# A change to a kernel

A Trainium2 kernel in raw Bass. Each change is traced through the code before it is run; then its result is given, and at the end why.

## The inputs

From the reference program:

~~~python
D_MODEL = 1024
BATCH = 1
SEQ = 1024
DEPTH = 2
EPS = 1e-5
ATTN_HEADS = 8
ATTN_KV_HEADS = 2
HEAD_DIM = 64
WINDOW = 128
ATTN_BLOCK = 128
ATTN_WIDTH = ATTN_HEADS * HEAD_DIM
KV_WIDTH = ATTN_KV_HEADS * HEAD_DIM
POOL_WINDOWS = (2, 4, 8, 16)
POOL_GROUPS = 4
POOL_WIDTH = D_MODEL // 2
POOL_GROUP_DIM = POOL_WIDTH // POOL_GROUPS
AP_IN = ATTN_WIDTH + 2 * KV_WIDTH + POOL_WIDTH
AP_OUT = ATTN_WIDTH + POOL_WIDTH
SSD_INNER = 2 * D_MODEL
SSD_HEAD_DIM = 64
SSD_HEADS = SSD_INNER // SSD_HEAD_DIM
SSD_GROUPS = 4
SSD_STATE = 128
SSD_CONV = 4
SSD_CHUNK = 128
SSD_CONV_DIM = SSD_INNER + 2 * SSD_GROUPS * SSD_STATE
SSD_IN = 2 * SSD_INNER + 2 * SSD_GROUPS * SSD_STATE + SSD_HEADS
FFN_HIDDEN = -(-8 * D_MODEL // (3 * 256)) * 256
N_EVEN = (DEPTH + 1) // 2
N_ODD = DEPTH // 2
kernel_name = "hybrid_swa_sink_pool_ssd_trunk"
_drawn_inputs = setup_inputs
def setup_inputs(seed: int = 0) -> dict:
    key = jax.random.key(seed)
    ks = jax.random.split(key, 24)
    f32 = jnp.float32
    def nrm(k, shape, scale):
        return jax.random.normal(k, shape, f32) * scale
    x = jax.random.normal(ks[0], (BATCH, SEQ, D_MODEL), f32)
    mix_norm_w = 1.0 + nrm(ks[1], (DEPTH, D_MODEL), 0.1)
    ap_w_in = nrm(ks[2], (N_EVEN, D_MODEL, AP_IN), D_MODEL ** -0.5)
    ap_sinks = nrm(ks[3], (N_EVEN, ATTN_HEADS), 0.5)
    pool_w = nrm(ks[4], (N_EVEN, POOL_GROUPS, POOL_GROUP_DIM, POOL_GROUP_DIM), POOL_GROUP_DIM ** -0.5)
    pool_scale = 1.0 + nrm(ks[5], (N_EVEN, POOL_WIDTH), 0.1)
    ap_w_out = nrm(ks[6], (N_EVEN, AP_OUT, D_MODEL), AP_OUT ** -0.5)
    ssd_w_in = nrm(ks[7], (N_ODD, D_MODEL, SSD_IN), D_MODEL ** -0.5)
    ssd_conv_w = nrm(ks[8], (N_ODD, SSD_CONV, SSD_CONV_DIM), SSD_CONV ** -0.5)
    ssd_conv_b = nrm(ks[9], (N_ODD, SSD_CONV_DIM), 0.02)
    dt0 = jnp.exp(jax.random.uniform(ks[10], (N_ODD, SSD_HEADS), f32, math.log(1e-3), math.log(1e-1)))
    ssd_dt_bias = dt0 + jnp.log(-jnp.expm1(-dt0))
    ssd_A_log = jnp.log(jax.random.uniform(ks[11], (N_ODD, SSD_HEADS), f32, 1.0, 16.0))
    ssd_D = 1.0 + nrm(ks[12], (N_ODD, SSD_HEADS), 0.1)
    ssd_norm_w = 1.0 + nrm(ks[13], (N_ODD, SSD_INNER), 0.1)
    ssd_w_out = nrm(ks[14], (N_ODD, SSD_INNER, D_MODEL), SSD_INNER ** -0.5)
    ffn_norm_w = 1.0 + nrm(ks[15], (DEPTH, D_MODEL), 0.1)
    w_gate = nrm(ks[16], (DEPTH, D_MODEL, FFN_HIDDEN), D_MODEL ** -0.5)
    w_up = nrm(ks[17], (DEPTH, D_MODEL, FFN_HIDDEN), D_MODEL ** -0.5)
    w_down = nrm(ks[18], (DEPTH, FFN_HIDDEN, D_MODEL), FFN_HIDDEN ** -0.5)
    final_norm_w = 1.0 + nrm(ks[19], (D_MODEL,), 0.1)
    return {"x": x, "mix_norm_w": mix_norm_w, "ap_w_in": ap_w_in, "ap_sinks": ap_sinks,
            "pool_w": pool_w, "pool_scale": pool_scale, "ap_w_out": ap_w_out,
            "ssd_w_in": ssd_w_in, "ssd_conv_w": ssd_conv_w, "ssd_conv_b": ssd_conv_b,
            "ssd_dt_bias": ssd_dt_bias, "ssd_A_log": ssd_A_log, "ssd_D": ssd_D,
            "ssd_norm_w": ssd_norm_w, "ssd_w_out": ssd_w_out, "ffn_norm_w": ffn_norm_w,
            "w_gate": w_gate, "w_up": w_up, "w_down": w_down, "final_norm_w": final_norm_w}
def setup_inputs(seed=0):
    import zlib
    import numpy as np
    out = dict(_drawn_inputs(seed))
    spreads = {}
    factors = {'ap_sinks': 8.0, 'ssd_conv_b': 2.99}
    for name, (base, spread) in spreads.items():
        noise = np.random.default_rng([zlib.crc32(name.encode()), seed]).standard_normal(out[name].shape)
        drawn = base * np.exp(spread * noise) if base else spread * noise
        out[name] = __import__('jax').numpy.asarray(drawn.astype(out[name].dtype))
    for name, factor in factors.items():
        out[name] = (out[name] * factor).astype(out[name].dtype)
    return out
~~~

## The kernel

This version passes the check below. Parts that the changes do not touch are left out, as marked.

~~~python
from contextlib import ExitStack
import concourse.bass as bass
from concourse import mybir
F32 = mybir.dt.float32
F32R = mybir.dt.float32r
ALU = mybir.AluOpType
ACT = mybir.ActivationFunctionType
AX_X = mybir.AxisListType.X
P = 128
EPS = 1e-5
NEG = -1e30
WINDOWS = (2, 4, 8, 16)
# ... lines 13 to 22 left out
    def count(self, name, more=0):
        v = self.n[name] + more
        return v if self.i is None or not self.per.get(name) else self.i * self.per[name] + v
    def add(self, name, k=1):
        self.n[name] += k
# ... lines 28 to 35 left out
class Order:
    def __init__(self, names):
        self.at = {name: i + 1 for i, name in enumerate(names)}
        assert len(self.at) == len(names)
        self.total, self.seen = len(names), 0
    def count(self, layer, *name):
        return layer * self.total + self.at[name]
    def step(self, layer, *name):
        self.seen += 1
        assert self.seen == self.count(layer, *name), (self.seen, layer, name)
LATE_SUM = {5: "T1", 6: "T2", 7: "T3", 4: "T4"}
FIRST_PAIR = ("M1g", "M2g", "M1u", "M2u", "M5g", "M6g", "M3g", "M7g", "M5u", "M6u", "M4g", "M3u", "M7u")
TILE_ORDER = (0, 1, 2, 4, 3, 5, 6, 7)
NEXT_PAIR = ("M2g", "M5g", "M6g", "M3g", "M7g", "M1u", "M4g", "M2u", "M5u", "M6u", "M3u", "M7u")
def trunk(nc, x, mix_norm_w, ap_w_in, ap_sinks, pool_w, pool_scale, ap_w_out, ssd_w_in, ssd_conv_w,
          ssd_conv_b, ssd_dt_bias, ssd_A_log, ssd_D, ssd_norm_w, ssd_w_out, ffn_norm_w, w_gate, w_up,
          w_down, final_norm_w, out):
    S, DM = x.shape[1], x.shape[2]
    NT = S // P
    NK = DM // P
# ... lines 56 to 62 left out
    SH = ssd_D.shape[1]
# ... lines 64 to 84 left out
    with ExitStack() as ctx:
        def sb(name, shape, dt=F32):
            return ctx.enter_context(nc.sbuf_tensor(name, shape, dt))
        def sem(name):
            return ctx.enter_context(nc.semaphore(name))
        xres = sb("xres", [P, NT, DM])
        xn_at = nc.sbuf_base
        xres_at = xn_at - 4 * NT * DM
        xn_hi = sb("xn_hi", [P, NK, S], F32R)
        xn_lo = sb("xn_lo", [P, NK, S], F32R)
# ... lines 95 to 100 left out
        ident = sb("ident", [P, P])
# ... lines 102 to 105 left out
        sink, dt_bias, exp_a, p_scale = small[:, 0:8], small[:, 8:40], small[:, 40:72], small[:, 72:76]
        ssq, std, rstd = small[:, 76:84], small[:, 84:92], small[:, 92:100]
        row_max, neg_max, row_sum, sink_exp = (
            [small[:, a + 4 * r:a + 4 * r + 4] for r in range(3)] for a in (100, 112, 124, 136))
# ... lines 110 to 117 stand in the diff
            n = 1
# ... lines 119 to 122 left out
        ps = ctx.enter_context(nc.psum_tensor("ps", [P, 8, BANK], F32))
        def pair(n):
            return ps[:, 2 * (n % 2):2 * (n % 2) + 2, :]
        def flat(ap):
            return ap.rearrange("p a b -> p (a b)")
        def f(ap):
            return ap.bitcast(F32)
# ... lines 130 to 167 left out
        H2 = NK // 2
        PRODUCT_UNIT = {1: 2, 2: 8, 5: 13, 6: 12, 3: 5, 7: 9, 4: 10}
        norm_wf, norm_wp = unit_at("norm_wf", 7, 0, [DM]), at("norm_wp", 4 * S, [DM])
        xs_n = [unit_at(f"xs_n{i}", 8 + i, 0, [DM]) for i in range(2)]
# ... lines 172 to 174 left out
        wdt = unit_at("wdt", 3, 0, [NK, SH])
        wdt_two = unit_at("wdt_two", 3, NK * SH, [NK, 2 * SH], F32R)
        wdt_hi, wdt_lo = wdt_two[:, :, 0:SH], wdt_two[:, :, SH:]
        ones = unit_at("ones", 3, 3 * NK * SH, [P], F32R)
        fold = unit_at("fold", 3, 3 * NK * SH + P, [SH])
        dtT = unit_at("dtT", 4, 0, [S])
        wv = {"g": unit_at("wv_g", 0, 0, [NK, 2 * P]), "u": unit_at("wv_u", 3, 0, [NK, 2 * P])}
# ... lines 182 to 221 left out
        parked_x = nc.dram_tensor("parked_x", (NT, P, DM), F32, kind="Internal").ap()
# ... lines 223 to 232 left out
        def pT_banks(j):
# ... lines 234 to 239 stand in the diff
            return t2_pairs[layer]["gu".index(m)][:, 0, :]
        def bank_b(layer, m):
            return t2_pairs[layer]["gu".index(m)][:, 1, :]
# ... lines 243 to 287 left out
            def count(self, more=0):
                return self.n + more if self.i is None else self.i * self.per + (self.n + more)
# ... lines 290 to 318 left out
        comb_hi_order = Order([("B11", 0), ("B21", 0), ("B11", 1), ("B21", 1), ("B11", 2), ("B21", 2), ("B12", 0), ("B22", 0),
# ... lines 320 to 322 left out
                               ("T3", 2), ("T3", 3), ("T4", 0), ("T4", 1), ("T4", 2), ("T4", 3)])
        comb_lo_order = Order([("B22", 0), ("T1", 0), ("T2", 0), ("B22", 1), ("T1", 1), ("B22", 2),
                               ("B22", 3), ("T1", 2), ("T1", 3), ("T2", 1), ("T2", 2), ("T2", 3),
# ... lines 326 to 331 stand in the diff
        def q_pair(p, m):
            return Q_BLOCKS[2 * p + "gu".index(m)]
        def q_blocks(g, n):
            return (bc_ + g, cc_ + g) if n == "bc" else tuple(xc + g * BG + 2 * int(n[1]) + i for i in range(2))
        def q_rows(g, n):
# ... lines 337 to 342 stand in the diff
            first = (2, 6)[i] if i < 2 else (2, 0, 6, 4)[(i - 2) % 4]
            return ps[:, first:first + 2, :]
# ... lines 345 to 362 left out
        q_copy_order = Order([(0, n) for n in ("M1g", "M1u", "M5g", "M6g", "M5u", "M6u")]
                             + [(p, n) for p in range(1, NQ - 1) for n in ("M1g", "M5g", "M6g", "M1u", "M5u", "M6u")]
                             + [(NQ - 1, n) for n in ("M1g", "M5g", "M6g")])
# ... lines 366 to 380 stand in the diff
        M1_TILES = (0, 1, 2, 7, 4, 5, 6, 3)
# ... lines 382 to 384 left out
        add_order = Order(adds)
# ... lines 386 to 402 left out
        def nt_banks(tt):
            return ps[:, 4:6, :] if tt % 2 else ps[:, 0:2, :]
        LAST = 3
        def down_count(layer, j, p, t_=3):
# ... lines 407 to 415 left out
        x_loaded = [sem(f"x_loaded{t}") for t in range(NT)]
        norm_w_loaded, const_loaded, wdt_loaded = sem("norm_w_loaded"), sem("const_loaded"), sem("wdt_loaded")
# ... lines 418 to 431 left out
        parked = [sem("parked0"), sem("parked1")]
# ... lines 433 to 443 left out
        down_full, down_added = sem("down_full"), sem("down_added")
        nt_full, nt_split = sem("nt_full"), sem("nt_split")
        wdt_hi_done, wdt_split = sem("wdt_hi_done"), sem("wdt_split")
        dts_v, dts_a = sem("dts_v"), sem("dts_a")
        gc_ready = sem("gc_ready")
        bc_loaded = [sem("bc_loaded0"), sem("bc_loaded1")]
        bc_hi_done, bc_lo_done, bc_full = sem("bc_hi_done"), sem("bc_lo_done"), sem("bc_full")
        q_loaded = {"g": sem("q_g_loaded"), "u": sem("q_u_loaded")}
        q_turn_full, q_val_ready = sem("q_turn_full"), sem("q_val_ready")
        q_turn_hi, q_turn_lo, q_pool_done = sem("q_turn_hi"), sem("q_turn_lo"), sem("q_pool_done")
        q_sum_ready, q_hi_done, q_lo_done = sem("q_sum_ready"), sem("q_hi_done"), sem("q_lo_done")
        q_full, q_copied, q_c_ready = sem("q_full"), sem("q_copied"), sem("q_c_ready")
        dt_rows_full, dtT_ready = sem("dt_rows_full"), sem("dtT_ready")
# ... lines 457 to 463 stand in the diff
        cb_freed, xdt_ready, m_ready = sem("cb_freed"), sem("xdt_ready"), sem("m_ready")
# ... lines 465 to 481 left out
        def _(sp):
# ... lines 483 to 527 left out
            def ffn(layer):
# ... lines 529 to 582 left out
                for s in range(5, SLICES):
                    load_slice(s // NP, s % NP)
                    if s in parts:
                        sp.wait_ge(h_ready, h_order.count(layer, NP - 1, "S3"))
# ... lines 587 to 597 stand in the diff
                        tt = back[s]
                        q = TILE_ORDER.index(tt)
# ... lines 600 to 602 left out
                        sp.dma_start(xres[:, tt, :], parked_x[tt]).then_inc(x_loaded[tt], 16)
            w_in = ssd_w_in[0]
            blocks = w_in[:, 0:(dtc // P) * P].rearrange("(k p) (j c) -> p k j c", p=P, c=P)
# ... lines 606 to 613 stand in the diff
                sp.dma_start(conv_rows[g * NCB + k], row_buffer(i)).then_inc(row_stored[i % 4], 16)
# ... lines 615 to 620 left out
            def q_stage():
# ... lines 622 to 631 left out
                for p in range(NQ - 1):
# ... lines 633 to 639 left out
                    else:
                        sp.dma_start(wdt[:, :, :], w_in[:, dtc:dtc + SH].rearrange("(k p) c -> p k c", p=P))\
                            .then_inc(wdt_loaded, 16)
                    store_row(row_at(p, "u", 1))
# ... lines 644 to 649 stand in the diff
# ... lines 650 to 658 left out
                if g == 0:
                    sp.wait_ge(q_lo_done, q_lo_order.count(0, NQ - 1, "M4g"))
# ... lines 661 to 686 left out
                for k in range(3, GP):
# ... lines 688 to 701 stand in the diff
# ... lines 702 to 704 left out
            for tt in range(4):
                sp.wait_ge(final_ready, tt + 1)
                sp.dma_start(out[0, tt * P:(tt + 1) * P, :], xres[:, tt, :]).then_inc(stored, 16)
            sp.wait_ge(final_ready, NT - 1)
            sp.dma_start(out[0, (NT - 2) * P:(NT - 1) * P, :], xres[:, NT - 2, :]).then_inc(stored, 16)
            sp.wait_ge(final_ready, NT)
            sp.dma_start(out[0, (NT - 1) * P:, BANK:], xres[:, NT - 1, BANK:]).then_inc(stored, 16)
        @block.gpsimd
        def _(pool):
# ... lines 714 to 834 left out
            def q_stage():
                def q_lo_of(p, mn):
                    m, n = mn[2], int(mn[1])
                    pool.wait_ge(q_hi_done, q_hi_order.count(0, p, mn))
                    v = wv[m]
                    src = {1: v[:, 0:H2, 0:P], 2: v[:, H2:, 0:P], 4: v[:, H2:, P:]}.get(n, q_val[n][:, :, :])
                    pool.tensor_tensor(q_lo[n][:, :, :], src, f(q_hi[n][:, :, :]), ALU.subtract).then_inc(q_lo_done, 1)
                    q_lo_order.step(0, p, mn)
                def q_sum(p, m, n):
# ... lines 844 to 850 stand in the diff
# ... lines 851 to 861 left out
                def turn_lo1(i):
                    cols = slice(i * P, (i + 1) * P)
                    pool.wait_ge(q_turn_hi, q_turn_hi_order.count(0, "T1", i))
                    pool.wait_ge(q_val_ready, q_val_order.count(0, "T2", i))
                    pool.tensor_tensor(t1_lo[:, :, cols], t1_new[:, :, cols], f(t1_hi[:, :, cols]), ALU.subtract)\
                        .then_inc(q_pool_done, 1)
                    q_pool_order.step(0, "T1", i)
                def turn_t4(i):
                    cols = slice(i * P, (i + 1) * P)
                    pool.wait_ge(q_val_ready, q_val_order.count(0, "T2", i))
# ... lines 872 to 874 left out
                def turn_lo3(i):
                    cols = slice(BANK + i * P, BANK + (i + 1) * P)
                    pool.wait_ge(q_turn_hi, q_turn_hi_order.count(0, "T3", i))
# ... lines 878 to 883 stand in the diff
                    q_lo_of(p, "M5" + m)
                    q_sum(p, m, 3)
# ... lines 886 to 901 stand in the diff
                turn_t4(1)
                q_lo_of(0, "M1g")
# ... lines 904 to 912 left out
                for p in range(1, NQ):
                    last = p == NQ - 1
                    q_lo_of(p, "M1g")
# ... lines 916 to 928 stand in the diff
                        q_lo_of(p, "M2u")
# ... lines 930 to 933 left out
            def ssd_group(g, last=False):
                piece = in_group(g)
                if g == 0:
                    pool.wait_ge(q_c_ready, q_c_order.count(0, NQ - 2, "22u"))
# ... lines 938 to 983 left out
        def _(act):
# ... lines 985 to 1030 left out
            def table(function):
                act.activation(scratch, eps[:, :], function)
# ... lines 1033 to 1328 left out
            def tap0(i):
# ... lines 1330 to 1345 left out
            def row_silu(i):
                act.wait_ge(taps_done, i + 1)
                act.activation(row_buffer(i), row_buffer(i), ACT.Silu).then_inc(row_done, 1)
            def q_stage():
                def q_hi_of(p, mn):
                    m, n = mn[2], int(mn[1])
                    if m == "u":
                        act.wait_ge(q_full, q_order.count(0, p, f"M{n}g"))
                    elif p:
                        act.wait_ge(q_full, q_order.count(0, p - 1, f"M{n}u"))
# ... lines 1356 to 1362 stand in the diff
                        src = q_val[n][:, :, :]
                    act.activation(q_hi[n][:, :, :], src, ACT.Copy).then_inc(q_hi_done, 1)
                    q_hi_order.step(0, p, mn)
                def q_copy(p, mn):
# ... lines 1367 to 1370 left out
                        act.wait_ge(q_c_ready, q_c_order.count(0, p - 1, blk))
# ... lines 1372 to 1378 stand in the diff
                    turn_split(act.activation(xn_hi[:, 0:H2, cols], lo_k, ACT.Copy), "B12", i)
                    turn_split(act.activation(xn_hi[:, H2:, cols], hi_k, ACT.Copy), "B22", i)
                def turn_hi(n, i):
                    c1, c2 = slice(i * P, (i + 1) * P), slice(BANK + i * P, BANK + (i + 1) * P)
                    dst, src = {"T1": (t1_hi[:, :, c1], t1_new[:, :, c1]), "T2": (comb_hi[:, :, c1], comb_val[:, :, c1]),
                                "T3": (comb_hi[:, :, c2], comb_val[:, :, c2]), "T4": (t4_hi[:, :, c1], t4_val[:, :, c1])}[n]
                    if n == "T4":
                        act.wait_ge(q_pool_done, q_pool_order.count(0, "T4", i))
                    else:
                        act.wait_ge(q_val_ready, q_val_order.count(0, n, i))
                    turn_split(act.activation(dst, src, ACT.Copy), n, i)
# ... lines 1390 to 1407 stand in the diff
                table(ACT.Silu)
                q_hi_of(0, "M1g")
# ... lines 1410 to 1444 left out
                for p in range(1, NQ - 1):
# ... lines 1446 to 1469 left out
                    q_hi_of(p + 1, "M6g")
                    tap0(row_at(p, "u", 1))
# ... lines 1472 to 1493 stand in the diff
                act.wait_ge(dts_v, 3)
                act.activation(gda_hi[:, :].rearrange("p (g c h) -> p g c h", g=G, h=HG),
                               D[6][:, :, :].rearrange("p c (g h) -> p g c h", h=HG), ACT.Copy).then_inc(dts_a, 1)
# ... lines 1497 to 1598 left out
        def _(pe):
# ... lines 1600 to 1617 left out
            def transposed(p, src):
                p = p.rearrange("p a (b c) -> p (a b) c", c=P)
                for k in range(NK):
                    ins = pe.transpose(p[:, k, :], src[:, k * P:(k + 1) * P], ident[:, :])
                t.add("tile")
                return ins
# ... lines 1624 to 1650 left out
            def plain_T(tt):
# ... lines 1652 to 1654 left out
                if tt == 0:
                    pe.wait_ge(down_added, add_order.count(0, "M7", 1, 0, 1))
                elif tt == 1:
                    pe.wait_ge(down_added, add_order.count(0, "M7", 3, 0, 1))
                transposed(nt_banks(tt), xs_n[tt % 2]).then_inc(nt_full, 1)
            def turn_T(i):
# ... lines 1661 to 1670 stand in the diff
                p_hi, p_lo = split_of(piece)
                tok = slice(half * BANK, (half + 1) * BANK)
# ... lines 1673 to 1676 left out
            def column_sums(dst, piece, half, part, blocks=range(NK)):
                w = split_of(piece)[part == 1]
                x_ = xn_lo if part == 2 else xn_hi
                tok = slice(half * BANK, (half + 1) * BANK)
# ... lines 1681 to 1696 left out
            def rows(bank, n, parts, first=True, last=True, ready=None):
                tok, col = slice(n // 2 * P, (n // 2 + 1) * P), slice(n % 2 * BANK, (n % 2 + 1) * BANK)
# ... lines 1699 to 1989 left out
            def bc_sums(i, half, part, blocks=range(NK)):
                dst = row_banks(i)[:, half, :]
                w, x_ = (bc_hi, bc_lo)[part == 1][i], (xn_hi, xn_lo)[part == 2]
                tok = slice(half * BANK, (half + 1) * BANK)
                for k in blocks:
                    ins = pe.matmul(dst, w[:, k, :], x_[:, k, tok], start=part == 0 and k == 0,
                                    stop=part == 2 and k == NK - 1, skip_group_check=True)
                return ins
            def q_product(p, mn):
                m, n = mn[2], int(mn[1])
                pe.wait_ge(q_hi_done, q_hi_order.count(0, p, mn))
# ... lines 2001 to 2007 stand in the diff
                    pe.wait_ge(taps_done, (row_at(p - 1, m, 1) if p else "gu".index(m)) + 1)
# ... lines 2009 to 2026 left out
                if (p, m) == (0, "g") and n in LATE_SUM:
# ... lines 2028 to 2033 left out
                    if n == 7:
                        pe.wait_ge(q_pool_done, q_pool_order.count(0, "T3", 0))
# ... lines 2036 to 2042 left out
            def dt_rows(half):
# ... lines 2044 to 2059 stand in the diff
                ins.then_inc(dt_full, 1)
# ... lines 2061 to 2070 left out
            def q_stage():
                pe.wait_ge(bc_lo_done, 2)
                pe.wait_ge(nt_split, NT // 2)
                pe.wait_ge(down_added, add_order.count(0, "M3", 0, 4, 1))
# ... lines 2075 to 2080 left out
                pe.wait_ge(down_added, add_order.count(0, "M3", 2, 4, 1))
                bc_sums(1, 0, 0)
                turn_T(2)
# ... lines 2084 to 2097 stand in the diff
                for p in range(1, NQ - 1):
                    q_product(p, "M1g")
# ... lines 2100 to 2112 left out
                p = NQ - 1
                q_product(p, "M1g")
# ... lines 2115 to 2127 stand in the diff
            def ssd_group(g, last=False):
# ... lines 2129 to 2140 left out
                def token_major(c):
                    tok = slice(c * P, (c + 1) * P)
# ... lines 2143 to 2152 left out
                    for b in range(BG):
# ... lines 2154 to 2160 stand in the diff
                    decay_sum_rows()
                    pe.wait_ge(taps_done, row_at(NQ - 1, "g", 1) + 1)
                    token_major(0)
                    pe.wait_ge(taps_done, row_at(NQ - 1, "g", 2) + 1)
# ... lines 2165 to 2174 left out
                for c in range(NT):
                    tok = slice(c * P, (c + 1) * P)
# ... lines 2177 to 2239 left out
        def _(dve):
# ... lines 2241 to 2314 left out
            def ffn(layer, outs):
# ... lines 2316 to 2337 left out
                    value(dve.tensor_tensor(t1_val[:, :, c2], lo_k, comb_val[:, :, c1], ALU.subtract), "T1", i)
# ... lines 2339 to 2342 left out
                    value(dve.tensor_tensor(comb_val[:, :, c1], hi_k, t1_val[:, :, c2], ALU.subtract), "T2", i)
                def tail_t3(i):
                    lo_k, hi_k, c1, c2 = views(i)
                    value(dve.tensor_tensor(comb_val[:, :, c2], hi_k, comb_val[:, :, c2], ALU.subtract), "T3", i)
# ... lines 2347 to 2349 left out
                    low(dve.tensor_tensor(xn_lo[:, H2:, c2], hi_k, f(xn_hi[:, H2:, c2]), ALU.subtract), "B22", i)
# ... lines 2351 to 2353 left out
                    value(dve.tensor_tensor(t4_val[:, :, c1], t4_val[:, :, c1], comb_val[:, :, c1], ALU.subtract), "T4", i)
# ... lines 2355 to 2372 left out
                    low(dve.tensor_tensor(t4_lo[:, :, c1], t4_val[:, :, c1], f(t4_hi[:, :, c1]), ALU.subtract), "T4", i)
# ... lines 2374 to 2471 left out
                def add_down(n, t_, first, half):
                    j, tt = DOWN.index(n), first + t_
# ... lines 2474 to 2480 stand in the diff
                    dve.tensor_tensor(dst, down_banks(layer, j)[t_], dst, ALU.add).then_inc(down_added, 1)
                    add_order.step(layer, n, t_, first, half)
                def final(tt):
                    if tt == NT - 1:
                        normed(4, tt, xres[:, tt, BANK:], norm_wp, cols=slice(BANK, DM)).then_inc(final_ready, 1)
                    else:
                        normed(4, tt, xres[:, tt, :], norm_wp).then_inc(final_ready, 1)
                def plain(tt):
                    if tt >= 6:
                        dve.wait_ge(q_turn_full, tt - 5)
# ... lines 2491 to 2493 left out
                def plain_lo(tt):
                    tok = slice(tt * P, (tt + 1) * P)
# ... lines 2496 to 2568 left out
            def q_stage(last_norm):
                def value(ins, *name):
                    ins.then_inc(q_val_ready, 1)
                    q_val_order.step(0, *name)
                def low(ins, *name):
# ... lines 2574 to 2580 stand in the diff
                    dve.wait_ge(q_turn_hi, q_turn_hi_order.count(0, "B22", i))
                    dve.wait_ge(x_parked[0], 16 * 4)
                    value(dve.tensor_tensor(t1_new[:, :, c1], lo_k, comb_val[:, :, c1], ALU.subtract), "T1", i)
                    dve.wait_ge(q_val_ready, q_val_order.count(0, "T1", i))
                    value(dve.tensor_tensor(comb_val[:, :, c1], hi_k, t1_new[:, :, c1], ALU.subtract), "T2", i)
                    value(dve.tensor_tensor(comb_val[:, :, c2], hi_k, comb_val[:, :, c2], ALU.subtract), "T3", i)
                def turn_rests(i):
                    lo_k, hi_k, c1, c2 = views(i)
                    dve.wait_ge(q_turn_hi, q_turn_hi_order.count(0, "B22", i))
                    low(dve.tensor_tensor(xn_lo[:, 0:H2, c2], lo_k, f(xn_hi[:, 0:H2, c2]), ALU.subtract), "B12", i)
                    low(dve.tensor_tensor(xn_lo[:, H2:, c2], hi_k, f(xn_hi[:, H2:, c2]), ALU.subtract), "B22", i)
# ... lines 2592 to 2600 left out
                def q_block(p, blk, m):
                    n, c = {"11": (2, 1), "12": (3, 6), "22": (7, 5)}[blk]
                    dve.wait_ge(q_copied, q_copy_order.count(0, p, f"M{c}{m}"))
                    dve.wait_ge(q_full, q_order.count(0, p, f"M{n}{m}"))
                    dst = q_bank(m, "22") if blk == "22" else q_bank(m, n)
                    dve.tensor_tensor(dst, q_bank(m, n), q_tmp[blk + m][:, :], ALU.add).then_inc(q_c_ready, 1)
                    q_c_order.step(0, p, blk + m)
                def taps(i):
                    g, k = ROWS[i]
                    full, row = flat(row_banks(i)), row_buffer(i)
                    dve.wait_ge(tap0_done, i + 1)
                    for shift in range(1, CONV):
                        tap = GC_TAP + k * CONV + CONV - 1 - shift
                        ins = dve.scalar_tensor_tensor(row[:, shift:], full[:, 0:S - shift], gconst[:, g, tap:tap + 1],
                                                       row[:, shift:], ALU.mult, ALU.add)
                        if shift < CONV - 1:
                            step(ins)
                        else:
                            ins.then_inc(taps_done, 1)
# ... lines 2620 to 2629 stand in the diff
                taps(1)
# ... lines 2631 to 2647 left out
                for p in range(1, NQ - 1):
# ... lines 2649 to 2657 left out
                    taps(row_at(p, "u", 1))
                p = NQ - 1
# ... lines 2660 to 2671 stand in the diff
                    return d[:, :, :].rearrange("p c (g h) -> p g c h", h=HG)
# ... lines 2673 to 2677 left out
                step(dve.tensor_tensor(dtv[:, :, :], ps[:, 4, 0:NT * SH].rearrange("p (c s) -> p c s", s=SH),
# ... lines 2679 to 2691 stand in the diff
                step(dve.tensor_tensor(lu[:, :, :], lu[:, :, :], eq[:, :, :], ALU.add))
# ... lines 2693 to 2696 left out
                dve.wait_ge(dts_a, 4)
# ... lines 2698 to 2704 left out
# ... lines 2705 to 2710 stand in the diff
# ... lines 2711 to 2822 left out
            def ssd_group(g, last=False):
# ... lines 2824 to 2904 left out
# ... lines 2905 to 2912 stand in the diff
# ... lines 2913 to 2952 left out
~~~

## The check

Each version is built for the chip and then run in the instruction-level simulator with its race detector on. The run must end, and the outputs must be finite and agree with the reference within bounds. A version can fail by a data race, a semaphore race, a deadlock, NaN or inf, wrong values, a read of memory that it has not written, or a refusal by the build. The simulator fills memory that was never written with NaN and refuses most reads of bytes that still belong to an earlier tile.

## Change 1, to the kernel above

~~~diff
--- before.py
+++ after.py
@@ -110,8 +110,10 @@
         rms = small[:, 148:156]
         inv_count, one_col, neg_sink = small[:, 156:172], small[:, 172:173], sb("neg_sink", [P, 8])
         scratch = small[:, 173:174]
+        if nc.sbuf_base % 64:
+            sb("shared_pad", [P, 8])
         shared_at = nc.sbuf_base
-        assert shared_at % 32 == 0
+        assert shared_at % 64 == 0
         SHARED = 12 * S
         sb("shared", [P, SHARED])
         def at(name, start, shape, dt=F32, origin=shared_at):
@@ -234,6 +236,8 @@
             return pair(j) if j >= 2 * NT - 2 else ps[:, 4:6, :]
         def turn_banks(layer, q):
             return t2_pairs[layer][q % 2] if q < 6 else ps[:, 2 * q - 8:2 * q - 6, :]
+        def turn_at(i):
+            return ps[:, 3:8:4, :] if i == 2 else nt_banks(4 + i % 3)
         def tail_banks(layer, i):
             return turn_banks(layer, TILE_ORDER.index(4 + i))
         def bank_a(layer, m):
@@ -326,6 +330,7 @@
                                ("T3", 1), ("T3", 2), ("T3", 3), ("T4", 0), ("T4", 1), ("T4", 2), ("T4", 3)])
         comb_pool_order = Order([("T3lo", 0)])
         NQ = 6
+        TURNS = (0, 2, 1, 3)
         Q_FIRST = FIRST_PAIR
         Q_BLOCKS = [(0, "x0"), (0, "x1")] + [(g, n) for g in range(1, G) for n in ("bc", "x0", "x1")]
         assert len(Q_BLOCKS) == 2 * NQ - 1
@@ -337,6 +342,8 @@
             return [(g, k) for k in ((0, 1) if n == "bc" else (2 + 2 * int(n[1]), 3 + 2 * int(n[1])))]
         ROWS = [(0, 0), (0, 1)] + [r for g, n in Q_BLOCKS for r in q_rows(g, n)]
         assert sorted(ROWS) == [(g, k) for g in range(G) for k in range(NCB)]
+        def q_load_count(p, m):
+            return sum(32 if q_pair(q, m)[1] == "bc" else 16 for q in range(p + 1))
         def row_at(p, m, blk):
             return 2 + 4 * p + 2 * "gu".index(m) + blk - 1
         def row_banks(i):
@@ -366,15 +373,17 @@
         q_c_order = Order([(0, n) for n in ("11g", "11u", "12g", "22g", "12u", "22u")]
                           + [(p, n) for p in range(1, NQ - 1) for n in ("11g", "12g", "22g", "11u", "12u", "22u")]
                           + [(NQ - 1, n) for n in ("11g", "12g", "22g")])
-        q_val_order = Order([(n, i) for i in range(4) for n in ("T1", "T2", "T3")])
+        q_val_order = Order([(n, i) for i in TURNS for n in ("T1", "T2", "T3")])
         q_turn_hi_order = Order([(n, i) for i in range(4) for n in ("B11", "B21")]
-                                + [(n, i) for i in range(4) for n in ("V12", "B12", "B22", "T1", "T2")]
+                                + [(n, i) for i in range(3) for n in ("V12", "B12", "B22")]
+                                + [(n, 0) for n in ("T1", "T2")] + [(n, 3) for n in ("V12", "B12", "B22")]
+                                + [(n, i) for i in TURNS[1:] for n in ("T1", "T2")]
                                 + [(n, i) for n in ("T3", "T4") for i in range(4)])
-        q_turn_lo_order = Order([(n, i) for i in range(4) for n in ("B12", "B22")]
+        q_turn_lo_order = Order([(n, i) for i in TURNS for n in ("B12", "B22")]
                                 + [("T2", i) for i in range(4)] + [("T3", i) for i in range(1, 4)]
                                 + [("T4", i) for i in range(4)])
-        q_pool_order = Order([("T1", i) for i in range(4)] + [("T4", i) for i in range(4)] + [("T3", 0)])
-        BC_SLICES = (40, 44)
+        q_pool_order = Order([("T1", i) for i in TURNS] + [("T4", i) for i in range(4)] + [("T3", 0)])
+        BC_SLICES = (17, 20)
         DOWN = ("M1", "M2", "M5", "M6", "M4", "M7", "M3")
         ADDS_TO = {"M1": ((4, 0), (4, 1), (0, 0), (0, 1)), "M2": ((4, 0),), "M5": ((4, 1), (0, 1)),
                    "M6": ((4, 1), (0, 0), (0, 1)), "M4": ((0, 0),), "M7": ((0, 0), (0, 1)), "M3": ((4, 1),)}
@@ -457,7 +466,7 @@
         tap0_done, taps_done, row_done = sem("tap0_done"), sem("taps_done"), sem("row_done")
         row_stored = [sem(f"row_stored{i}") for i in range(4)]
         rows_loaded = [sem("rows_loaded0"), sem("rows_loaded1")]
-        x_parked, x_back = [sem("x_parked0"), sem("x_parked1")], sem("x_back")
+        x_parked = [sem("x_parked0"), sem("x_parked1")]
         cb_full, xsT_full = sem("cb_full"), sem("xsT_full")
         sumT_ready, sums_stored = sem("sumT_ready"), sem("sums_stored")
         decay_loaded = [sem("decay_loaded0"), sem("decay_loaded1")]
@@ -587,11 +596,11 @@
                         for b in range(*parts[s]):
                             sp.dma_start(hidden[NP - 1][:, b * BANK:(b + 1) * BANK], h_set[:, b * BANK:(b + 1) * BANK])\
                                 .then_inc(h_stored, 16)
-                    if layer == 0 and s in (30, 31):
-                        i = s - 30
+                    if layer == 0 and s in (12, 13):
+                        i = s - 12
                         cols = ssd_w_in[0][:, (bc_, cc_)[i] * P:((bc_, cc_)[i] + 1) * P].rearrange("(k p) c -> p k c", p=P)
                         sp.dma_start(bc_raw[i][:, :, :], cols).then_inc(bc_loaded[i], 16)
-                    if layer == 0 and s == 55:
+                    if layer == 0 and s == 26:
                         sp.wait_ge(bc_lo_done, 2)
                         load_q(0, "g")
                     if s in back:
@@ -606,8 +615,13 @@
             rows = ssd_w_out[0].rearrange("(j p) n -> p j n", p=P)
             def load_q(p, m):
                 g, n = q_pair(p, m)
-                for h, b in enumerate(q_blocks(g, n)):
-                    sp.dma_start(wv[m][:, :, h * P:(h + 1) * P], blocks[:, :, b, :]).then_inc(q_loaded[m], 16)
+                first, second = q_blocks(g, n)
+                if second == first + 1:
+                    cols = w_in[:, first * P:(first + 2) * P].rearrange("(k p) c -> p k c", p=P)
+                    sp.dma_start(wv[m][:, :, :], cols).then_inc(q_loaded[m], 16)
+                else:
+                    sp.dma_start(wv[m][:, :, 0:P], blocks[:, :, first, :]).then_inc(q_loaded[m], 16)
+                    sp.dma_start(wv[m][:, :, P:], blocks[:, :, second, :]).then_inc(q_loaded[m], 16)
             def store_row(i):
                 g, k = ROWS[i]
                 sp.wait_ge(row_done, i + 1)
@@ -644,6 +658,9 @@
                     store_row(row_at(p, "u", 2))
             ffn(0)
             q_stage()
+            def load_back(*tiles):
+                for tt in tiles:
+                    sp.dma_start(xres[:, tt, :], parked_x[tt]).then_inc(x_loaded[tt], 16)
             def ssd_group(g):
                 piece = in_group(g)
                 def load_decay(c):
@@ -688,14 +705,21 @@
                     load_piece(k)
                     for c in DECAY_AFTER_PIECE.get(k, ()):
                         load_decay(c)
-                    if g == 0 and k == 5:
+                    if g == 0 and k == 3:
+                        sp.wait_ge(gc_ready, 1)
+                        load_back(0, 1)
+                    if g == 0 and k == 4:
                         store_row(row_at(NQ - 1, "g", 1))
                         store_row(row_at(NQ - 1, "g", 2))
-                        sp.wait_ge(gc_ready, 1)
+                        load_back(2)
+                    if g == 0 and k == 5:
+                        load_back(3)
+                    if g == 0 and k == 6:
                         for i in range(4):
                             sp.wait_ge(row_stored[i], 16 * ((len(ROWS) - 1 - i) // 4 + 1))
-                        for tt in range(NT):
-                            sp.dma_start(xres[:, tt, :], parked_x[tt]).then_inc(x_back, 16)
+                        load_back(4, 5)
+                if g == 0:
+                    load_back(6, 7)
                 t.add("chunk", NT)
                 t.add("out", 2 * NT)
             t = Tally(chunk=0, out=2 * NT)
@@ -844,7 +868,7 @@
                     v = wv[m]
                     a11, a12, a21, a22 = v[:, 0:H2, 0:P], v[:, H2:, 0:P], v[:, 0:H2, P:], v[:, H2:, P:]
                     if n == 5:
-                        pool.wait_ge(q_loaded[m], 32 * (p + 1))
+                        pool.wait_ge(q_loaded[m], q_load_count(p, m))
                     if m == "u":
                         pool.wait_ge(q_full, q_order.count(0, p, f"M{n}g"))
                     elif p:
@@ -878,6 +902,12 @@
                     pool.tensor_tensor(comb_lo[:, :, cols], comb_val[:, :, cols], f(comb_hi[:, :, cols]), ALU.subtract)\
                         .then_inc(q_pool_done, 1)
                     q_pool_order.step(0, "T3", i)
+                def step_weights():
+                    pool.wait_ge(wdt_hi_done, 1)
+                    pool.tensor_tensor(wdt_lo, wdt[:, :, :], f(wdt_hi), ALU.subtract).then_inc(wdt_split, 1)
+                    pool.memset(f(ones[:, :]), 1.0).then_inc(wdt_split, 1)
+                    pool.tensor_tensor(fold[0:2 * SH, :], ident[0:2 * SH, 0:SH], ident[0:2 * SH, SH:2 * SH], ALU.add)\
+                        .then_inc(wdt_split, 1)
                 def sums_and_lo(p, m):
                     q_sum(p, m, 5)
                     q_sum(p, m, 6)
@@ -886,16 +916,19 @@
                     q_lo_of(p, "M6" + m)
                     q_lo_of(p, "M3" + m)
                     q_sum(p, m, 7)
+                    if p == NQ - 1:
+                        step_weights()
                     q_lo_of(p, "M7" + m)
+                pool.wait_ge(q_turn_full, 3)
                 q_sum(0, "g", 5)
+                turn_lo1(0)
                 q_sum(0, "g", 6)
+                turn_lo1(2)
                 q_sum(0, "g", 3)
+                turn_lo1(1)
+                q_lo_of(0, "M5g")
+                q_lo_of(0, "M6g")
                 q_sum(0, "g", 7)
-                q_lo_of(0, "M5g")
-                turn_lo1(0)
-                q_lo_of(0, "M6g")
-                turn_lo1(1)
-                turn_lo1(2)
                 turn_lo1(3)
                 q_lo_of(0, "M3g")
                 turn_t4(0)
@@ -916,13 +949,7 @@
                     q_lo_of(p - 1, "M4u")
                     q_lo_of(p, "M2g")
                     sums_and_lo(p, "g")
-                    if last:
-                        pool.wait_ge(wdt_hi_done, 1)
-                        pool.memset(f(ones[:, :]), 1.0).then_inc(wdt_split, 1)
-                        pool.tensor_tensor(wdt_lo, wdt[:, :, :], f(wdt_hi), ALU.subtract).then_inc(wdt_split, 1)
-                        pool.tensor_tensor(fold[0:2 * SH, :], ident[0:2 * SH, 0:SH], ident[0:2 * SH, SH:2 * SH], ALU.add)\
-                            .then_inc(wdt_split, 1)
-                    else:
+                    if not last:
                         q_lo_of(p, "M1u")
                     q_lo_of(p, "M4g")
                     if not last:
@@ -1356,7 +1383,7 @@
                     elif n in (1, 2):
                         act.wait_ge(bc_full, 1)
                     if n in (1, 2, 4):
-                        act.wait_ge(q_loaded[m], 32 * (p + 1))
+                        act.wait_ge(q_loaded[m], q_load_count(p, m))
                         src = {1: wv[m][:, 0:H2, 0:P], 2: wv[m][:, H2:, 0:P], 4: wv[m][:, H2:, P:]}[n]
                     else:
                         act.wait_ge(q_sum_ready, q_sum_order.count(0, p, m, n))
@@ -1372,7 +1399,7 @@
                     act.activation(q_tmp[blk][:, :], q_bank(m, n), ACT.Copy).then_inc(q_copied, 1)
                     q_copy_order.step(0, p, mn)
                 def turn_first(i):
-                    lo_k, hi_k = (nt_banks(4 + i)[:, r, :].rearrange("p (k c) -> p k c", c=P) for r in range(2))
+                    lo_k, hi_k = (turn_at(i)[:, r, :].rearrange("p (k c) -> p k c", c=P) for r in range(2))
                     cols = slice(BANK + i * P, BANK + (i + 1) * P)
                     act.wait_ge(q_turn_full, i + 1)
                     turn_split(act.activation(comb_val[:, :, cols], lo_k, ACT.Copy), "V12", i)
@@ -1390,18 +1417,18 @@
                 for tt in range(4, NT):
                     last_square(0, tt)
                 turn_first(0)
+                turn_first(1)
+                turn_first(2)
                 act.wait_ge(x_parked[0], 16 * 4)
                 turn_hi("T1", 0)
                 turn_hi("T2", 0)
-                q_hi_of(0, "M5g")
-                turn_first(1)
+                turn_first(3)
+                turn_hi("T1", 2)
+                turn_hi("T2", 2)
                 turn_hi("T1", 1)
                 turn_hi("T2", 1)
+                q_hi_of(0, "M5g")
                 q_hi_of(0, "M6g")
-                turn_first(2)
-                turn_hi("T1", 2)
-                turn_hi("T2", 2)
-                turn_first(3)
                 turn_hi("T1", 3)
                 turn_hi("T2", 3)
                 q_hi_of(0, "M3g")
@@ -1472,22 +1499,21 @@
                     q_hi_of(p + 1, "M3g")
                     q_hi_of(p + 1, "M7g")
                 p = NQ - 1
+                act.wait_ge(wdt_loaded, 16)
+                act.activation(wdt_hi, wdt[:, :, :], ACT.Copy).then_inc(wdt_hi_done, 1)
                 q_copy(p, "M1g")
                 row_silu(row_at(p - 1, "u", 1))
-                act.wait_ge(wdt_loaded, 16)
-                act.activation(wdt_hi, wdt[:, :, :], ACT.Copy).then_inc(wdt_hi_done, 1)
                 tap0(row_at(p - 1, "u", 2))
                 q_hi_of(p, "M4g")
                 q_copy(p, "M5g")
                 row_silu(row_at(p - 1, "u", 2))
+                act.activation(exp_a, exp_a, ACT.Exp).then_inc(dts_a, 1)
                 q_copy(p, "M6g")
                 act.wait_ge(q_full, q_order.count(0, p, "M2g"))
                 hi(Piece(SSD0))
-                table(ACT.Exp)
-                tap0(row_at(p, "g", 1))
                 act.wait_ge(dts_v, 1)
                 act.activation(D[2][:, :, :], D[1][:, :, :], ACT.Exp, scale=-1.0).then_inc(dts_a, 1)
-                act.activation(exp_a, exp_a, ACT.Exp).then_inc(dts_a, 1)
+                tap0(row_at(p, "g", 1))
                 act.wait_ge(dts_v, 2)
                 act.activation(D[4][:, :, :], D[3][:, :, :], ACT.Ln).then_inc(dts_a, 1)
                 hi(Piece(SSD0 + 1))
@@ -1661,10 +1687,16 @@
                 pe.wait_ge(xn_ready, t.count("tile", 1))
                 if i < 2:
                     pe.wait_ge(nt_split, i + 3)
+                elif i == 2:
+                    pe.wait_ge(down_added, add_order.count(0, "M3", 3, 4, 1))
                 else:
-                    pe.wait_ge(q_turn_lo, q_turn_lo_order.count(0, "B22", i - 2))
-                    pe.wait_ge(q_val_ready, q_val_order.count(0, "T3", i - 2))
-                transposed(nt_banks(4 + i), xs_n[i % 2]).then_inc(q_turn_full, 1)
+                    pe.wait_ge(q_turn_lo, q_turn_lo_order.count(0, "B22", 0))
+                    pe.wait_ge(q_val_ready, q_val_order.count(0, "T3", 0))
+                p = turn_at(i)
+                for k in range(NK):
+                    ins = pe.transpose(p[:, k // H2, k % H2 * P:(k % H2 + 1) * P], xs_n[i % 2][:, k * P:(k + 1) * P], ident[:, :])
+                t.add("tile")
+                ins.then_inc(q_turn_full, 1)
             def split_of(piece):
                 return [w[piece.slot][:, :].rearrange("p (k c) -> p k c", c=P) for w in (w_hi, w_lo)]
             def columns(dst, piece, half, blocks=range(NK)):
@@ -2001,7 +2033,7 @@
                 if n == 1 and p:
                     pe.wait_ge(taps_done, row_at(p - 1, m, 2) + 1)
                 elif n == 1:
-                    i = 2 + "gu".index(m)
+                    i = {"g": 3, "u": 1}[m]
                     pe.wait_ge(q_turn_lo, q_turn_lo_order.count(0, "B22", i))
                     pe.wait_ge(q_val_ready, q_val_order.count(0, "T3", i))
                 elif n == 2:
@@ -2044,16 +2076,17 @@
                 tok = slice(half * BANK, (half + 1) * BANK)
                 for k in range(NK):
                     if k:
-                        pe.matmul(ps[0:SH, 4 + half, :], wdt_hi[:, k, :], xn_lo[:, k, tok], start=False, stop=False,
+                        pe.matmul(ps[0:SH, 6 + half, :], wdt_hi[:, k, :], xn_lo[:, k, tok], start=False, stop=False,
                                   skip_group_check=True)
-                    ins = pe.matmul(ps[0:2 * SH, 4 + half, :], wdt_two[:, k, :], xn_hi[:, k, tok], start=k == 0,
+                    ins = pe.matmul(ps[0:2 * SH, 6 + half, :], wdt_two[:, k, :], xn_hi[:, k, tok], start=k == 0,
                                     stop=k == NK - 1, skip_group_check=True)
                     if k == 0:
-                        pe.matmul(ps[0:SH, 4 + half, :], wdt_hi[:, k, :], xn_lo[:, k, tok], start=False, stop=False,
+                        pe.matmul(ps[0:SH, 6 + half, :], wdt_hi[:, k, :], xn_lo[:, k, tok], start=False, stop=False,
                                   skip_group_check=True)
                 return ins
             def folds():
                 pe.wait_ge(dtT_ready, 1)
+                pe.wait_ge(taps_done, row_at(NQ - 2, "u", 2) + 1)
                 for tt in range(NT):
                     ins = pe.matmul(ps[:, 4, tt * SH:(tt + 1) * SH], dtT[0:2 * SH, tt * P:(tt + 1) * P], fold[0:2 * SH, :],
                                     start=True, stop=True)
@@ -2084,14 +2117,15 @@
                 bc_sums(1, 0, 1)
                 bc_sums(1, 0, 2)
                 turn_T(3)
-                pe.wait_ge(down_added, add_order.count(0, "M3", 3, 4, 1))
                 pe.wait_ge(q_turn_hi, q_turn_hi_order.count(0, "B22", 3))
+                pe.wait_ge(q_turn_lo, q_turn_lo_order.count(0, "B22", 2))
+                pe.wait_ge(q_val_ready, q_val_order.count(0, "T3", 2))
                 bc_sums(0, 1, 0)
                 bc_sums(0, 1, 1)
                 bc_sums(1, 1, 0)
-                bc_sums(1, 1, 1)
                 pe.wait_ge(q_turn_lo, q_turn_lo_order.count(0, "B22", 3))
                 bc_sums(0, 1, 2).then_inc(bc_full, 1)
+                bc_sums(1, 1, 1)
                 bc_sums(1, 1, 2).then_inc(bc_full, 1)
                 for mn in Q_FIRST:
                     q_product(0, mn)
@@ -2115,13 +2149,13 @@
                 q_product(p - 1, "M4u")
                 q_product(p, "M2g")
                 q_product(p, "M5g")
-                q_product(p, "M6g")
                 pe.wait_ge(wdt_split, 3)
-                pe.wait_ge(taps_done, row_at(p - 1, "u", 2) + 1)
+                pe.wait_ge(taps_done, row_at(p - 1, "u", 1) + 1)
                 dt_rows(0)
                 dt_rows(1).then_inc(dt_rows_full, 1)
+                q_product(p, "M6g")
+                folds()
                 q_product(p, "M3g")
-                folds()
                 q_product(p, "M7g")
             ffn(0)
             q_stage()
@@ -2154,7 +2188,6 @@
                         ins = pe.transpose(ps[:, XS, b * P:(b + 1) * P], yx[:, b, tok], ident[:, :])
                     ins.then_inc(xsT_full, 1)
                 if g == 0:
-                    pe.wait_ge(taps_done, row_at(NQ - 2, "u", 1) + 1)
                     z_half(0)
                     q_product(NQ - 1, "M4g")
                     z_half(1)
@@ -2474,7 +2507,7 @@
                     dst = xres[:, tt, half * BANK:(half + 1) * BANK]
                     dve.wait_ge(down_full, down_count(layer, j, NP - 1, t_))
                     if n == "M1":
-                        dve.wait_ge(x_loaded[tt], 16 * (layer + 2))
+                        dve.wait_ge(x_loaded[tt], 16 * (2 + 2 * layer))
                     else:
                         dve.wait_ge(down_added, max(add_order.count(layer, q, t_, first, half) for q in DOWN[:j]
                                                     if (first, half) in ADDS_TO[q]))
@@ -2574,7 +2607,7 @@
                     ins.then_inc(q_turn_lo, 1)
                     q_turn_lo_order.step(0, *name)
                 def views(i):
-                    lo_k, hi_k = (nt_banks(4 + i)[:, r, :].rearrange("p (k c) -> p k c", c=P) for r in range(2))
+                    lo_k, hi_k = (turn_at(i)[:, r, :].rearrange("p (k c) -> p k c", c=P) for r in range(2))
                     return lo_k, hi_k, slice(i * P, (i + 1) * P), slice(BANK + i * P, BANK + (i + 1) * P)
                 def turn_sums(i):
                     lo_k, hi_k, c1, c2 = views(i)
@@ -2620,10 +2653,10 @@
                 turn_sums(0)
                 turn_rests(0)
                 last_norm()
+                turn_sums(2)
+                turn_rests(2)
                 turn_sums(1)
                 turn_rests(1)
-                turn_rests(2)
-                turn_sums(2)
                 turn_rests(3)
                 turn_sums(3)
                 taps(0)
@@ -2660,12 +2693,11 @@
                 taps(row_at(p - 1, "u", 2))
                 q_block(p, "11", "g")
                 dve.wait_ge(dt_rows_full, 1)
-                dve.tensor_copy(dtT[0:2 * SH, :], flat(ps[:, 4:6, :])[0:2 * SH, :]).then_inc(dtT_ready, 1)
-                q_block(p, "12", "g")
-                step_sizes(lambda: q_block(p, "22", "g"), lambda: taps(row_at(p, "g", 1)))
-                taps(row_at(p, "g", 2))
+                dve.tensor_copy(dtT[0:2 * SH, :], flat(ps[:, 6:8, :])[0:2 * SH, :]).then_inc(dtT_ready, 1)
+                step_sizes(lambda: q_block(p, "12", "g"), lambda: q_block(p, "22", "g"), lambda: taps(row_at(p, "g", 1)),
+                           lambda: taps(row_at(p, "g", 2)))
             dtv, w1, eq, dA, dm, lu = D[0], D[3], D[5], D[6], D[6], D[7]
-            def step_sizes(block_22, first_taps):
+            def step_sizes(block_12, block_22, first_taps, last_taps):
                 def tiles(row):
                     return row.unsqueeze(1).to_broadcast([P, NT, SH])
                 def by_group(d):
@@ -2679,13 +2711,14 @@
                                        tiles(dt_bias), ALU.add))
                 dve.scalar_tensor_tensor(D[1][:, :, :], dtv[:, :, :], -1.0, dtv[:, :, :], ALU.mult, ALU.max)\
                     .then_inc(dts_v, 1)
-                block_22()
-                dve.wait_ge(dts_a, 1)
+                block_12()
+                dve.wait_ge(dts_a, 2)
                 dve.tensor_scalar(w1[:, :, :], D[2][:, :, :], 1.0, None, ALU.add).then_inc(dts_v, 1)
                 dve.wait_ge(dts_v, 2)
                 dve.scalar_tensor_tensor(eq[:, :, :], w1[:, :, :], 1.0, D[2][:, :, :], ALU.is_equal, ALU.mult)
                 step(dve.tensor_scalar(dm[:, :, :], w1[:, :, :], 1.0, 1e-30, ALU.subtract, ALU.max))
                 step(dve.reciprocal(dm[:, :, :], dm[:, :, :]))
+                block_22()
                 dve.wait_ge(dts_a, 3)
                 step(dve.tensor_tensor(lu[:, :, :], D[4][:, :, :], D[2][:, :, :], ALU.mult))
                 step(dve.tensor_tensor(lu[:, :, :], lu[:, :, :], dm[:, :, :], ALU.mult))
@@ -2705,6 +2738,7 @@
                 step(dve.tensor_copy(D[7][:, :, :].rearrange("p c s -> p (c s)"), ps[:, 5, 0:G * NT * HG]))
                 dve.tensor_tensor(flat_g(D[3][:, :, :].rearrange("p c s -> p (c s)")),
                                   flat_g(D[7][:, :, :].rearrange("p c s -> p (c s)")), acs, ALU.subtract).then_inc(dts_v, 1)
+                last_taps()
             dve.wait_ge(masks_ready, 12 + PAD)
             first_norm(2)
             dve.wait_ge(const_T, 1)
@@ -2905,8 +2939,8 @@
                 def outs(tt):
                     if tt == 0:
                         reciprocal_rms(0)
-                        if g == 0:
-                            dve.wait_ge(x_back, 16 * NT)
+                    if g == 0:
+                        dve.wait_ge(x_loaded[tt], 16 * 3)
                     add_out(rms, last)
                     add_out(rms, last)
                     if tt < 2:
~~~

### Trace

1. Hunks in order.
 - Optional `shared_pad` (32 bytes per partition) and a 64-byte assert.
 - `turn_at`: PSUM banks for the four turn tiles.
 - `TURNS`, `q_load_count`, and the Orders for `q_val`, `q_turn_hi`, `q_turn_lo`, `q_pool`; `BC_SLICES` moves.
 - `x_back` removed; `x_loaded[tt]` takes its place.
 - SP: bc loads at slices 12/13, first q load at 26, one DMA for adjacent blocks, staged `load_back`.
 - Pool: new interleave and `step_weights`.
 - ACT: turn order, `wdt_hi` and `exp_a` earlier, `table(ACT.Exp)` gone.
 - PE: `turn_T` banks and waits, M1 waits, `dt_rows` in banks 6/7, bc order, `folds` earlier, one taps wait removed.
 - DVE: `x_loaded` thresholds, turn order, `step_sizes` with four callbacks.

2. Pad. If the base is 32 modulo 64, [P, 8] fp32 adds 32 bytes and the assert holds. Growth is negligible.

3. Banks of the turn tiles. `nt_banks(4 + i % 3)` gives i=0: banks 0,1; i=1: 4,5; i=3: 0,1 again. `ps[:, 3:8:4, :]` gives 3 and 7. The transposes write `p[:, k // H2, k % H2 * P:...]`, four 128-column blocks per bank, so each output stays in one 2 KiB bank. ACT and DVE both read through `turn_at(i)[:, r, :]`, the same banks.

4. Does turn 2 collide with the bc sums? `row_banks(0)` is 2,3 and `row_banks(1)` is 6,7. Half 0 uses banks 2 and 6, so the sums around `turn_T(2)` avoid 3 and 7. Half 1 writes 3 and 7, and before it PE now waits `q_turn_hi` B22 3, `q_turn_lo` B22 2 and `q_val` T3 2. B22 2 precedes B22 3 in the hi order, so all ACT reads of tile 2 are covered; the other two cover DVE. The wait on M3,3 moved ahead of `turn_T(2)` on the same PE stream, so it still precedes half 1. It is the wait that earlier licensed writing banks 3 and 7. Closed.

5. Reuse of banks 0,1 by turn 3: `turn_T(3)` waits B22 0 and T3 0, both DVE, and DVE itself waited for ACT's B22 0. Closed. ACT and DVE never read one turn tile together, since both DVE helpers first wait B22 of that tile; the PSUM collision rule of the Trainium skill covers read against read too, and this wait satisfies it.

6. Orders by hand. ACT: first 0,1,2; T1/T2 of 0; first 3; T1/T2 of 2, 1, 3. The Order lists precisely this. DVE sums: 0,2,1,3; rests: 0,2,1,3; both match TURNS. Pool `turn_lo1`: 0,2,1,3, then T4. Among the q values, pool sums remain 5,6,3,7 and lows remain M5, M6, M3. No step assert is visibly broken.

7. Can the turn stage lock? `turn_first(3)` needs `turn_T(3)`, which needs tile 7 from `last_norm` and DVE's turn 0. `last_norm` needs `q_turn_full` 2, and DVE's turn 0 needs `turn_first(0)` only. The `x_parked` wait comes after three firsts and does not depend on them in the printed lines. Pool's new `q_turn_full` 3 needs PE's tile 6, with no Pool work pending behind it. Pool `turn_lo1(2)` needs ACT T1 2 after first 3; ACT then needs `q_sum` 5 for M5g, already issued first. Pool's lo M6 needs `q_sum` 6, already earlier. Closed.

8. M1 waits: g waits tile 3 (banks 0,1), u waits tile 1 (banks 4,5). Tile 3 is last in both DVE Orders, so M1g's wait covers every tile anyway. In the bc tail, `bc_sums(1, 1, 1)` follows the wait for B22 3 and uses `xn_hi` with `bc_lo`; its bank 7 group was started by part 0. No bits of bank 3 are touched.

9. `q_load_count`. Blocks x are `xc + ... + i`, adjacent: one DMA, 16. Blocks bc are `bc_ + g` and `cc_ + g`, a distance of the group count, so two DMAs, 32. For g: p=0 gives 16, p=1 (index 2, bc) 48, p=5 (index 10, x1) ends the list. For u, p=0 is 16, p=2 (index 5, bc) 48. Both waiters shown use the function. `w_in` is assigned before `ffn(0)` runs. Destination [P, NK, 256] matches the source. Closed.

10. Earlier loads: 12/13, then split at 17/20, then the wait for `bc_lo_done` 2 at 26. With loading starting five slices ahead, the split precedes the wait in the same way as 30/31, 40/44, 55 did. Whether the units of `bc_raw` and `wv_g` are idle at those slices is decided in lines left out.

11. `dt_rows` in 6/7. With p=5, `row_at(4, "u", 1)` is 20, and (2,0,6,4)[18 % 4] is 6. So the taps wait for row 20 frees exactly banks 6,7. Row 21 sits at 4,5, and `folds` waits for it before writing bank 4. DVE copies `ps[:, 6:8, :]`, and `folds` waits `dtT_ready`, so the removed row-20 wait before `z_half(0)` is already met on PE, along with the new reader. Closed.

12. Does moving `wdt_hi` lock? ACT waits `wdt_loaded` before `q_copy(5, "M1g")`. SP issues wdt before `store_row(20)`, whose silu comes later on ACT. Pool `step_weights` follows `q_sum` 7, which is what ACT's M7g hi needs before reaching `wdt_hi`. PE waits `wdt_split` 3 after M5g; DVE's row 21 and block 11 need no product after M2g. SP's waits before wdt are partly left out, but no printed line makes them depend on the copy of M1g.

13. `step_sizes`. ACT increments: exp_a 1, D[2] 2, Ln 3, `gda_hi` 4. DVE waits 2 before D[2], 3 before D[4], 4 later. tap0 of row 22 needs block 12, which DVE now does before waiting 2. Block 22 comes after `dts_v` reaches 2, so Ln is free to run. PE's M3g and M7g follow `folds`, and DVE needs only `folds` for the first sums. `last_taps` sits where the old taps after the call sat. No cycle. Dropping the table call removes only a scratch write; the Trainium skill states that the back end puts table loads before activations.
 Does early exp_a lose its ordering after the constant load? `row_silu(21)` just before waits on DVE taps that come long after DVE's layer-0 use of constants; no printed line contradicts it.

14. x counts. Initial 16, back in layer 0 to 32, `load_back` to 48, back in layer 1 to 64. `16 * (2 + 2 * layer)` gives 32 and 64; `outs` at g 0 waits 48 for each tt. All eight tiles are loaded: 0,1; 2; 3; 4,5; 6,7. It needs k to reach 6, and GP is left out.

15. Is `load_back` too early? Tiles 0 to 3 now load before the wait on all row stores. T1's new values lie in xres guarded by `x_parked[0]`, and T1 products end at M5g of p=5, well before z pieces release slots for k=3. The exact places of the row buffers and t4 are left out, so the early overwrite remains the main exposure. The stores at k=4 instead of 5 require ACT to finish row 23 with pieces up to 4 only; the piece order on ACT there is also left out.

16. Weighing: every printed count, bank and order closes. The riskiest access is the turn 2 transpose in banks 3,7, closed by the B22 2 / T3 2 waits before the half 1 sums. What remains is unseen aliasing in xres (a race) and piece order at k=4 (a hang). The forecast is a pass.

Verdict before the run: it passes the check (chance of passing: 72 in 100).

### Result

The version passed the check. It also gave the right result on a Trainium2 chip.

## Why change 1 passed

A near version deadlocked:

~~~text
DeadlockException: Deadlock detected!
simulate(): machine quiescent with 12 timeline(s) still parked — deadlock:
  Core 0: PL waits for ACT, ACT waits for PL.
  Core 0: PL is stuck at I-2317 (TensorTensor, kernel.py:907): wdt_hi_done (Sem181) is 0 and must be >= 1. ACT I-5261 (Activation, kernel.py:1505) would add 1, but comes 6 instructions after I-5251, where ACT is stuck.
  Core 0: ACT is stuck at I-5251 (Activation, kernel.py:1391): q_sum_ready (Sem198) is 42 and must be >= 43. PL I-2322 (TensorTensor, kernel.py:884) would add 1, but comes 4 instructions after I-2317, where PL is stuck; 1 more instruction would add to it.
[cut]
~~~

From that version to this one:

~~~diff
--- before.py
+++ after.py
@@ -913,10 +913,10 @@
                     q_sum(p, m, 6)
                     q_lo_of(p, "M5" + m)
-                    if p == NQ - 1:
-                        step_weights()
                     q_sum(p, m, 3)
                     q_lo_of(p, "M6" + m)
                     q_lo_of(p, "M3" + m)
                     q_sum(p, m, 7)
+                    if p == NQ - 1:
+                        step_weights()
                     q_lo_of(p, "M7" + m)
                 pool.wait_ge(q_turn_full, 3)
@@ -1500,8 +1500,8 @@
                     q_hi_of(p + 1, "M7g")
                 p = NQ - 1
+                act.wait_ge(wdt_loaded, 16)
+                act.activation(wdt_hi, wdt[:, :, :], ACT.Copy).then_inc(wdt_hi_done, 1)
                 q_copy(p, "M1g")
                 row_silu(row_at(p - 1, "u", 1))
-                act.wait_ge(wdt_loaded, 16)
-                act.activation(wdt_hi, wdt[:, :, :], ACT.Copy).then_inc(wdt_hi_done, 1)
                 tap0(row_at(p - 1, "u", 2))
                 q_hi_of(p, "M4g")
~~~

The tightest place is the handshake over the step weights between Pool and ACT, two in-order streams. On ACT the loop's last trip (p = 4) ends with `q_hi_of(p + 1, "M3g")` and `q_hi_of(p + 1, "M7g")`, which wait on `q_sum_ready` for pair 5. Only after them comes the copy that raises `wdt_hi_done`. Pool's `step_weights` begins with `pool.wait_ge(wdt_hi_done, 1)`, so Pool must already have issued `q_sum(p, m, 3)` and `q_sum(p, m, 7)` of pair 5. In this version `step_weights()` stands after `q_sum(p, m, 7)`, so it has.

The near version called it before `q_sum(p, m, 3)`. Its message shows the cycle: Pool held at `wdt_hi_done` 0, ACT held with `q_sum_ready` at 42, needing 43; Pool's adding instruction came 4 after the one where it was stuck, with one more to follow. Those two are the sums 3 and 7. ACT's adding instruction came 6 after its own stuck one. Pool's move (hunk 1) breaks the cycle. Hunk 2 lifts the copy above `q_copy(p, "M1g")`, but it still follows the M3g and M7g splits, so alone it would not have (not run).

The rule comes from the code's order and the message.

The trace in hindsight. Step 12 decided it: "Pool `step_weights` follows `q_sum` 7, which is what ACT's M7g hi needs" is the line the near run turns on.

Step 13 holds in "the old taps after the call sat": the old `taps(row_at(p, "g", 2))` followed the whole `step_sizes` call, and `last_taps()` is now the last statement inside it. The place in the sequence is the same.

Step 7 is false in "DVE's turn 0 needs `turn_first(0)` only": `turn_sums` also holds `dve.wait_ge(x_parked[0], 16 * 4)` before T1, and `turn_T(3)` waits for T3 of tile 0. The pass shows that this wait is met.

Step 9 is false in "p=2 (index 5, bc) 48": for u the loads are 16 at p=0, 16 at p=1 (index 3, x0) and 32 at p=2, so the count is 64. Nothing follows from it, since both waiters call `q_load_count`.

Steps 10, 12 and 15 rested partly on left-out lines: the idle units, SP's waits before wdt, and the xres aliasing with the piece order. The pass settles these for the simulator, and the right result on the chip is evidence there for the run made.

To carry over. When a wait on another engine's result moves within an in-order stream, list what that engine must do before its increment and check that this stream has already issued everything those instructions wait for.
